# A change to a kernel

A Trainium2 kernel in raw Bass. Each change is traced through the code before it is run; then its result is given, and at the end why.

## The inputs

From the reference program:

~~~python
D_MODEL = 1024
BATCH = 1
SEQ = 512
DEPTH = 1
HEAD_DIM = 64
ATTN_HEADS = 8
ATTN_WIDTH = ATTN_HEADS * HEAD_DIM
ROPE_DIM = HEAD_DIM // 4
ROPE_THETA = 500000.0
DILATED_PATTERNS = ((128, 1), (512, 4), (2048, 16))
HG_HEADS = 4
HG_EXPAND = 128
HG_VDIM = 128
HG_KDIM = HG_HEADS * HG_EXPAND
HG_WIDTH = HG_HEADS * HG_VDIM
HG_CHUNK = 64
MIX_WIDTH = ATTN_WIDTH + HG_WIDTH
IN_SIZES = (ATTN_WIDTH, ATTN_WIDTH, ATTN_WIDTH, HG_KDIM, HG_KDIM, HG_WIDTH, HG_WIDTH)
IN_COLS = sum(IN_SIZES)
D_FF = 2816
EPS = 1e-6
NEG_INF = -1e30
DEPTH_2 = 2
N_HEADS = 8
N_KV = 2
HPG = N_HEADS // N_KV
ATTN_W = N_HEADS * HEAD_DIM
KV_W = N_KV * HEAD_DIM
CONV_CH = D_MODEL - ATTN_W
CONV_W = 3
D_MIX = ATTN_W + CONV_CH
CMP_BLOCK = 32
CMP_STRIDE = 16
CMP_HIDDEN = 256
SEL_BLOCK = 64
SEL_TOPN = 16
WINDOW = 512
WIN_QBLOCK = 128
SEL_QCHUNK = 64
N_EXPERTS = 8
TOP_K = 2
D_FF_EXPERT = 1408
N_DENSE = (DEPTH_2 + 1) // 2
N_MOE = DEPTH_2 // 2
ALPHA = (2 * DEPTH_2) ** 0.25
LN_EPS = 1e-5
def setup_inputs(seed=0):
    out = dict(first_inputs(seed))
    for name, value in second_inputs(seed + 1).items():
        if name != "x":
            out[name + "_2"] = value
    return out
def setup_inputs(seed=0):
    import zlib
    import numpy as np
    out = dict(_drawn_inputs(seed))
    spreads = {}
    factors = {'ffn1_norm': 3.188,
     'q_norm': 8.0,
     'k_norm': 8.0,
     'hg_out_norm': 4.497,
     'ffn2_norm': 5.525,
     'cmp_pos_2': 5.023,
     'cmp_b1_2': 8.0,
     'cmp_b2_2': 8.0}
    for name, (base, spread) in spreads.items():
        noise = np.random.default_rng([zlib.crc32(name.encode()), seed]).standard_normal(out[name].shape)
        drawn = base * np.exp(spread * noise) if base else spread * noise
        out[name] = jnp.asarray(drawn.astype(out[name].dtype))
    for name, factor in factors.items():
        out[name] = (out[name] * factor).astype(out[name].dtype)
    return out
~~~

## The kernel

This version passes the check below. Parts that the changes do not touch are left out, as marked.

~~~python
from contextlib import ExitStack
import numpy as np
import concourse.bass as bass
from concourse import mybir
F32 = mybir.dt.float32
F32R = mybir.dt.float32r
I32 = mybir.dt.int32
U32 = mybir.dt.uint32
ALU = mybir.AluOpType
ACT = mybir.ActivationFunctionType
AX = mybir.AxisListType
P = 128
S = 512
NT = S // P
D = 1024
KD = D // P
FF = 2816 // P
FF_PARTS = (12, 10)
HD = 64
# ... lines 20 to 26 left out
CHUNK = 64
# ... lines 28 to 30 left out
NE = 8
# ... lines 32 to 37 stand in the diff
PLAN = 16
NPAD = NCMP + 1
# ... lines 40 to 44 left out
TILE = P * P // P
# ... lines 46 to 52 stand in the diff
ITEM = 16 * TILE
IDENT, ONES_D, ONES_H, ROT, HMASK, LESS_D = (P * i for i in range(6))
NCONST = 6 * P
def vector_columns():
    at, col = 0, {}
# ... lines 58 to 73 left out
        for part, n in enumerate(FF_PARTS):
# ... lines 75 to 93 left out
def build(nc, t, out):
    sizes, first = stream_plan()
    with ExitStack() as ctx:
        def sb(name, shape, dt=F32, on=ctx):
            return on.enter_context(nc.sbuf_tensor(name, shape, dt))
        def sem(name):
            return ctx.enter_context(nc.semaphore(name))
        consts = sb("consts", [P, NCONST])
        vecs = sb("vecs", [P, NVEC])
        stack1 = ExitStack()
        xT = sb("xT", [P, KD, S], on=stack1)
        xh = sb("xh", [P, KD, S], F32R, on=stack1)
        xl = sb("xl", [P, KD, S], F32R, on=stack1)
        raw = sb("raw", [P, 2, SLOT], on=stack1)
        wh = sb("wh", [P, 2, SLOT], F32R, on=stack1)
# ... lines 109 to 113 left out
            silu_t = sb("silu_t", [P, 2, S], on=ffn_scope)
# ... lines 115 to 169 left out
        with ExitStack() as moe:
# ... lines 171 to 173 left out
            xtok = sb("xtok", [P, NT, D], on=moe)
            raw_m = sb("raw_m", [P, RAWS, 2 * D], on=moe)
            wmh = sb("wmh", [P, SPLITS, 2 * D], F32R, on=moe)
            wml = sb("wml", [P, SPLITS, 2 * D], F32R, on=moe)
            lastrow = sb("lastrow", [P, 2 * D], on=moe)
            xrow = sb("xrow", [P, D], on=moe)
            xrow_t = sb("xrow_t", [TAIL, D], on=moe)
            xg_hi = sb("xg_hi", [P, KD, P], F32R, on=moe)
            xg_lo = sb("xg_lo", [P, KD, P], F32R, on=moe)
            xg_tail = sb("xg_tail", [P, KD, TAIL], on=moe)
            sil = sb("sil", [P, 2, 256], on=moe)
            sil_tail = sb("sil_tail", [P, 2, HD], on=moe)
            hm_tail = sb("hm_tail", [P, 3, P], on=moe)
# ... lines 187 to 215 stand in the diff
        def vec(name):
            at, n = VCOL[name]
            return vecs[:, at:at + n]
        raw_loaded = [sem("raw_loaded0"), sem("raw_loaded1")]
        hi_ready, lo_ready, item_done, evac_done = (sem(n) for n in ("hi_ready", "lo_ready", "item_done", "evac_done"))
        consts_loaded, vecs_loaded, stored = sem("consts_loaded"), sem("vecs_loaded"), sem("stored")
        x_loaded = [sem(f"x_loaded{i}") for i in range(KD)]
        raw_first, hi_first, lo_first = sem("raw_first"), sem("hi_first"), sem("lo_first")
# ... lines 224 to 227 left out
        act_chain, dve_chain = sem("act_chain"), sem("dve_chain")
        n_sum, n_sq, n_stat, n_rstd, n_out, n_mean, n_ctr, n_bias = (sem(n) for n in (
            "n_sum", "n_sq", "n_stat", "n_rstd", "n_out", "n_mean", "n_ctr", "n_bias"))
        RMS = {"ffn1": 0, "mix": 1, "ffn2": 2}
        RMS_GAIN = {"ffn1": "ffn1_norm", "mix": "mix_norm", "ffn2": "ffn2_norm"}
        LN = {"ln_in": 0, "ln1_0": 1, "ln2_0": 2, "ln1_1": 3}
# ... lines 234 to 246 left out
        split_base, at = {}, 0
# ... lines 248 to 251 left out
        def by_part(ap, part):
            return ap.rearrange("p (m k c) -> p m k c", m=2, c=TILE)[:, :, 4 * part:4 * part + 4]
# ... lines 254 to 275 left out
        LATE_FIRST = (4, 5, 6, 7, 0, 1, 2, 3)
# ... lines 277 to 285 left out
        def flat(ap):
            return ap.rearrange("p a s -> p (a s)")
# ... lines 288 to 604 left out
            def copy(s):
                c, i = unit1(s)
                if s >= 4:
                    act.wait_ge(b_pv, s // 2 - 1)
                for g in range(2):
                    act.wait_ge(b_turned, 2 * s + g + 1)
                    nc.scalar.copy(pt1[:, (s // 2) % 2, 0:i + 1, g, s % 2],
                                   ps[:, 4 + g, 0:(i + 1) * P].rearrange("p (j q) -> p j q", q=P)).then_inc(b_copied, 1)
# ... lines 613 to 761 left out
        CACC, CSCORE, KEYS = 4, 4, 2
# ... lines 763 to 948 left out
            def copy(s):
                t, i, b, c = unit_of(s)
                if s >= 4:
                    act.wait_ge(b_pv, u0 // 2 + s // 2 - 1)
                for g in range(2):
                    act.wait_ge(b_turned, 2 * (u0 + s) + g + 1)
                    nc.scalar.copy(pt2[:, (s // 2) % 2, 0:i + 1, g, s % 2],
                                   ps[:, 4 + g, 0:(i + 1) * P].rearrange("p (j q) -> p j q", q=P)).then_inc(b_copied, 1)
# ... lines 957 to 986 left out
        def dve_mixer(dve, chain, l):
# ... lines 988 to 1147 left out
            for s in range(STEPS + 4):
# ... lines 1149 to 1170 left out
                for c in range(4):
                    if s == chunk_end(8 + c) + 3:
                        dve.wait_ge(x_hi, base + c + 1)
                        nc.vector.tensor_tensor(conv_part(wl, c), cy[:, c], conv_part(wh, c).bitcast(F32), ALU.subtract).then_inc(x_lo, 1)
        def cs_flat(g):
            return cs[:, g].rearrange("p i c n -> p (i c n)")
        m_turned, m_rows, m_logits, m_logits_out, m_folded, m_pair, m_pair_exp, m_picked, m_ranks, m_list = (sem(n) for n in (
# ... lines 1178 to 1190 stand in the diff
        NP_AT = PLAN - 1
        at = 0
        tab = {}
        for name, width in MTAB:
# ... lines 1195 to 1203 stand in the diff
        def ways(j):
            return 4 if j < 2 else 3
        def moe_size(n):
            n %= NI
            return 8 * up_size(n // 2) if n < UPS else D * min(2, FE - 2 * (n - UPS))
        def sp_moe(sp):
# ... lines 1210 to 1213 left out
            sp.wait_ge(evac_done, len(sizes))
            for n in range(RAWS):
                load(0, n)
            sp.dma_start(lastrow[:], t["lastrow"].to_broadcast([P, 2 * D])).then_inc(lastrow_loaded, 16)
            for tt in range(NT):
# ... lines 1219 to 1225 stand in the diff
                sp.wait_ge(e_done, n - RAWS + 1)
                load(0, n)
            sp.wait_ge(m_list, 1)
            passes = sp.value_load(plan[0:1, 0, NP_AT:NP_AT + 1], min_val=NE, max_val=NE + EXTRA)
            with sp.Fori(0, passes - 1) as q:
                expert = sp.value_load(plan[0:1, 1, bass.ds(q + 1, 1)], min_val=0, max_val=NE - 1)
                for n in range(NI):
                    sp.wait_ge(e_done, q * NI + (NI + n - RAWS + 1))
                    load(expert, n)
            for tt in range(NT):
                sp.wait_ge(f_row, tt + 1)
                sp.dma_start(out[tt * P:(tt + 1) * P], xtok[:, tt]).then_inc(stored, 16)
# ... lines 1238 to 1256 stand in the diff
                gather_next(p)
                pool.wait_ge(y_cleared, 16 * 2 * NT)
                pool.wait_ge(e_y_act, p + 2)
                pool.wait_ge(e_y_dve, p + 1)
# ... lines 1261 to 1272 left out
        def pe_moe(pe):
# ... lines 1274 to 1289 left out
            for tt in range(NT):
                mm = nc.tensor.matmul(ps[:, 5, tt * NE:(tt + 1) * NE], logits_t[:, tt * P:(tt + 1) * P], fold, start=True, stop=True)
            mm.then_inc(m_folded, 1)
# ... lines 1293 to 1314 stand in the diff
                if part:
                    for k in range(KD):
# ... lines 1317 to 1325 stand in the diff
                pe.wait_ge(y_added, 4 * (tt // 2) + 4)
                for half in range(2):
                    nc.tensor.matmul(ps[:, AT_BANK[tt] + half], ident, xtok[:, tt, half * S:(half + 1) * S], start=True, stop=False)
            def one_pass(p, final):
# ... lines 1330 to 1348 left out
                def up_full(n):
# ... lines 1350 to 1356 stand in the diff
                        cols = slice(2 * w * k, 2 * w * (k + 1))
                        dst = ps[:, grp % 2, 0:2 * w]
                        nc.tensor.matmul(dst, xg_hi[:, kk], wmh[:, n % SPLITS, cols], start=(kk == 0), stop=False)
                        nc.tensor.matmul(dst, xg_hi[:, kk], wml[:, n % SPLITS, cols], start=False, stop=False)
                        mm = nc.tensor.matmul(dst, xg_lo[:, kk], wmh[:, n % SPLITS, cols], start=False, stop=(kk == KD - 1))
# ... lines 1362 to 1369 stand in the diff
                    nc.tensor.transpose(ps[:, 5, 0:rows], hm_tail[0:rows, j], ident[0:rows, 0:rows]).then_inc(e_turn, 1)
# ... lines 1371 to 1396 left out
                for n in range(0, UPS, 4):
# ... lines 1398 to 1401 left out
                    up_tail(n).then_inc(e_done, 1)
                    up_tail(n + 1).then_inc(e_done, 1)
                    up_tail(n + 2)
# ... lines 1405 to 1412 stand in the diff
                if not final:
                    turn_x(p + 1, 0)
                down_tail(UPS).then_inc(e_done, 1)
                down_tail(UPS + 1).then_inc(e_done, 1)
# ... lines 1417 to 1454 left out
        def act_moe(act, chain):
# ... lines 1456 to 1460 left out
            nc.scalar.activation(pair[:, 0], pair[:, 0], ACT.Exp).then_inc(m_pair_exp, 1)
            def split(p, n, ahead=0):
                act.wait_ge(e_raw[n % RAWS], ((p + ahead) * (NI // RAWS) + (n // RAWS + 1)) * 16)
                if not (isinstance(p, int) and n < SPLITS):
# ... lines 1465 to 1472 stand in the diff
                    nc.scalar.copy(xg_tail.rearrange("p k c -> p (k c)"), ps[:, 2, 0:KD * TAIL]).then_inc(e_xtail, 1)
# ... lines 1474 to 1481 stand in the diff
                def silu(grp):
                    w, rows = up_size(grp), 32 * ways(grp // 2)
                    act.wait_ge(e_done, p * NI + (2 * grp + 2))
# ... lines 1485 to 1523 left out
                nc.scalar.activation(mv[:, tt, 3:4], mv[:, tt, 2:3], ACT.Exp, scale=-0.5).then_inc(f_rstd, 1)
# ... lines 1525 to 1532 stand in the diff
            for tt in range(NT):
# ... lines 1534 to 1540 left out
            nc.vector.tensor_tensor(pair[:, 0], top[:, :, 1], top[:, :, 0], ALU.subtract).then_inc(m_pair, 1)
            wide = [P, NT, NE]
            iota_b = iota8.unsqueeze(1).to_broadcast(wide)
# ... lines 1544 to 1589 stand in the diff
            chain.then(nc.vector.tensor_tensor_scan(over[:, 1], ones[0:1, 0:more], over[:, 0], 0.0, ALU.mult, ALU.add))
            chain.then(nc.vector.tensor_tensor(over[:, 2], over[:, 0], over[:, 1], ALU.mult))
            wide = [1, EXTRA, more]
            turn = iota[0:1, 1:1 + EXTRA].unsqueeze(2).to_broadcast(wide)
            chain.then(nc.vector.tensor_tensor(match[:, 0], over[:, 2:3].to_broadcast(wide), turn, ALU.is_equal))
            for rowno, value in ((0, iota[0:1, NE:NE + more]), (1, over[:, 3])):
                chain.then(nc.vector.tensor_tensor(match[:, 1], match[:, 0], value.unsqueeze(1).to_broadcast(wide), ALU.mult))
# ... lines 1597 to 1619 stand in the diff
                def glu(grp):
                    w, j, b = up_size(grp), grp // 2, grp % 2
                    ng = ways(j)
                    dve.wait_ge(e_silu, p * 6 + (grp + 1))
# ... lines 1624 to 1628 left out
                def hidden(j):
                    dve.wait_ge(e_ghi, p * 3 + (j + 1))
                    n = ways(j)
                    cols = slice(4 * j, 4 * j + n)
                    nc.vector.tensor_tensor(gg_lo[:, cols].rearrange("p k c -> p (k c)"), ps[:, 4, 0:n * P],
# ... lines 1634 to 1647 stand in the diff
                        dve.wait_ge(y_added, 4 * part + 2)
                    for tt in (2 * part, 2 * part + 1):
                        if c:
                            ins = nc.vector.tensor_tensor(xtok[:, tt], xtok[:, tt], yin[:, tt % 2, c], ALU.add)
                        else:
# ... lines 1653 to 1663 stand in the diff
# ... lines 1664 to 1674 left out
                    if n + 2 < NI:
                        split(p, n + 2)
                    elif not final:
# ... lines 1678 to 1694 stand in the diff
                one_pass(p, False)
            one_pass(dve.value_load(plan[0:1, 1, NP_AT:NP_AT + 1], min_val=NE - 1, max_val=NE + EXTRA - 1), True)
# ... lines 1697 to 1713 left out
        def _(sp):
# ... lines 1715 to 1720 stand in the diff
                        sp.wait_ge(lo_ready, n - 1)
# ... lines 1722 to 1727 stand in the diff
# ... lines 1728 to 1766 left out
            def then(self, ins):
                self.n += 1
                ins.then_inc(self.s, 1)
                self.eng.wait_ge(self.s, self.n)
        @block.gpsimd
        def _(pool):
# ... lines 1773 to 1808 left out
            def norm_bias(name):
                pool.wait_ge(x_lo, split_base[name] + KD)
                for c in range(KD):
                    nc.gpsimd.tensor_scalar(xT[:, c], xT[:, c], vec(LN_AFFINE[name][1])[:, c:c + 1], None, ALU.add).then_inc(n_bias, 1)
            def mixer_tables(l):
# ... lines 1814 to 1819 stand in the diff
# ... lines 1820 to 1830 left out
# ... lines 1831 to 1839 stand in the diff
                at, i = 8 * RMS[name], c if i is None else i
                if i >= 4:
                    act.wait_ge(r_sum, at + i - 3)
                elif at:
                    act.wait_ge(r_sum, at)
                nc.scalar.activation(sq[:, i % 4], xT[:, c], ACT.Square).then_inc(r_sq, 1)
# ... lines 1846 to 1921 left out
            def out_items(l, norm):
# ... lines 1923 to 1926 left out
# ... lines 1927 to 1942 stand in the diff
                n = first["inh"] + j
# ... lines 1944 to 1976 left out
        def _(dve):
            chain = Chain(dve, dve_chain)
            def rms_lo(name, c, i=None):
                dve.wait_ge(x_hi, split_base[name] + (c if i is None else i) + 1)
                nc.vector.scalar_tensor_tensor(xl[:, c], xT[:, c], vec(RMS_GAIN[name])[:, c:c + 1], xh[:, c].bitcast(F32),
                                               ALU.mult, ALU.subtract).then_inc(x_lo, 1)
# ... lines 1983 to 2110 left out
            def out_items(l, norm_name):
                for j in range(4):
# ... lines 2113 to 2117 left out
                    if j == 0:
# ... lines 2119 to 2133 stand in the diff
                slot = n % 2
# ... lines 2135 to 2170 left out
        def _(pe):
# ... lines 2172 to 2325 left out
            def ffn(name, split, ups, norm=None):
                for part, count in enumerate(FF_PARTS):
                    columns(f"{name}_up{part}", count, KD, xh, xl, x_lo, split_base[split],
                            order=LATE_FIRST if name == "ffn2" and part == 0 else None,
# ... lines 2330 to 2335 stand in the diff
            for tt in range(NT):
# ... lines 2337 to 2366 left out
        cols = slice(starts[grp], starts[grp + 1])
# ... lines 2368 to 2372 left out
    rows = wd[:, np.array(order).reshape(-1)].reshape(NE, FE, P, D)
# ... lines 2374 to 2379 left out
    consts = np.zeros((P, NCONST), np.float32)
# ... lines 2381 to 2406 left out
    tok = np.arange(NT)[None, :, None] * P + p[:, :, None]
# ... lines 2408 to 2411 left out
def lay_out(i):
# ... lines 2413 to 2419 left out
        at, n = VCOL[name]
# ... lines 2421 to 2469 left out
    t["ffn3_up"] = up_layout(i["ffn_wg_2"][0], i["ffn_wu_2"][0])
# ... lines 2471 to 2484 stand in the diff
    t["moe"] = expert_layout(i["moe_wg_2"][0], i["moe_wu_2"][0], i["moe_wd_2"][0])
# ... lines 2486 to 2497 left out
~~~

## The check

Each version is built for the chip and then run in the instruction-level simulator with its race detector on. The run must end, and the outputs must be finite and agree with the reference within bounds. A version can fail by a data race, a semaphore race, a deadlock, NaN or inf, wrong values, a read of memory that it has not written, or a refusal by the build. The simulator fills memory that was never written with NaN and refuses most reads of bytes that still belong to an earlier tile.

## Change 1, to the kernel above

~~~diff
--- before.py
+++ after.py
@@ -32,6 +32,8 @@
 FE = 1408 // P
 CAP = 160
 WIDE = 256
+ROOM = 640
+UNIT = 20
 TAIL = CAP - P
 BLOCKS = -(-S // CAP)
 EXTRA = (2 * S - NE) // CAP
@@ -46,7 +48,7 @@
 UPS = 12
 NI = UPS + 6
 RAWS, SPLITS = 6, 3
-MTAB = (("iota", WIDE), ("upper", P), ("ones", P), ("iota8", NE), ("fold", NE), ("ids", NT), ("empty", 2), ("stretch", 2),
+MTAB = (("iota", WIDE), ("upper", P), ("ones", P), ("iota8", NE), ("fold", NE), ("entries", NT * 8), ("stretch", 2),
         ("shift", 2), ("router", KD * 32),
         ("tokens", S))
 SLOT = 24 * TILE
@@ -187,29 +189,28 @@
             gg_tail = sb("gg_tail", [P, 3, P], on=moe)
             y_rows = sb("y_rows", [P, D], on=moe)
             y_tail = sb("y_tail", [P, 256], on=moe)
-            pick = sb("pick", [P, NT, WIDE], on=moe)
+            pick = sb("pick", [P, NT, CAP], on=moe)
             mtab = sb("mtab", [P, sum(w for _, w in MTAB)], on=moe)
             logits_t = sb("logits_t", [P, S], on=moe)
             rt = sb("rt", [P, 6, NT * NE], on=moe)
             top_at = sb("top_at", [P, NT, NE], U32, on=moe)
             pair = sb("pair", [P, 4, NT], on=moe)
-            picked = sb("picked", [P, NT, NE], on=moe)
-            tables = sb("tables", [P, NE, NT, 2], on=moe)
-            ranks = sb("ranks", [P, BLOCKS * NE, NT], on=moe)
+            picked = sb("picked", [P, NT + 1, NE], on=moe)
             rank_col = sb("rank_col", [P, NT], on=moe)
-            pcol = sb("pcol", [P, NT, 4], on=moe)
-            gidx = sb("gidx", [P, 2], U32, on=moe)
+            slot_f = sb("slot_f", [P, NT, 2], on=moe)
+            slot_at = sb("slot_at", [P, NT, 2], U32, on=moe)
+            found = sb("found", [P, 2, 4], on=moe)
             sidx = sb("sidx", [P, 2], U32, on=moe)
-            nxt = sb("nxt", [P, 3, 2], on=moe)
+            nxt = sb("nxt", [P, 2, 2], on=moe)
             cur = sb("cur", [P, 2], on=moe)
             over = sb("over", [1, 4, (BLOCKS - 1) * NE], on=moe)
             match = sb("match", [1, 2, EXTRA, (BLOCKS - 1) * NE], on=moe)
-            plan_f = sb("plan_f", [1, 2, PLAN], on=moe)
-            plan = sb("plan", [1, 2, PLAN], I32, on=moe)
+            plan_f = sb("plan_f", [1, 3, PLAN], on=moe)
+            plan = sb("plan", [1, 3, PLAN], I32, on=moe)
             bn = sb("bn", [P, NT, 2, 6], on=moe)
             yin = sb("yin", [P, 2, 2, D], on=moe)
             onehot = sb("onehot", [P, 2, S], on=moe)
-            at_row = sb("at_row", [P, 3, 2], on=moe)
+            at_row = sb("at_row", [P, 2, 2], on=moe)
             mv = sb("mv", [P, NT, 4], on=moe)
         ps = ctx.enter_context(nc.psum_tensor("ps", [P, 8, S], F32))
         ident = consts[:, IDENT:IDENT + P]
@@ -1178,13 +1179,14 @@
             "m_turned", "m_rows", "m_logits", "m_logits_out", "m_folded", "m_pair", "m_pair_exp", "m_picked", "m_ranks", "m_list"))
         tables3, rows_stored = sem("tables3"), sem("rows_stored")
         e_raw = [sem(f"e_raw{i}") for i in range(RAWS)]
-        e_hi, e_lo, e_done, e_pick, e_index, e_gidx, e_gather, e_xturn, e_xhi, e_xlo, e_xtail = (sem(n) for n in (
-            "e_hi", "e_lo", "e_done", "e_pick", "e_index", "e_gidx", "e_gather", "e_xturn", "e_xhi", "e_xlo", "e_xtail"))
-        e_silu, e_glu, e_turn, e_ghi, e_gtail, e_glo, e_next, e_sidx, e_y_act, e_y_dve, e_scatter, e_stored = (sem(n) for n in (
-            "e_silu", "e_glu", "e_turn", "e_ghi", "e_gtail", "e_glo", "e_next", "e_sidx", "e_y_act", "e_y_dve", "e_scatter", "e_stored"))
-        e_cols, e_empty, e_wide, e_ready = sem("e_cols"), sem("e_empty"), sem("e_wide"), sem("e_ready")
+        e_hi, e_lo, e_done, e_pick, m_slots, e_found, e_gather, e_xturn, e_xhi, e_xlo, e_xtail = (sem(n) for n in (
+            "e_hi", "e_lo", "e_done", "e_pick", "m_slots", "e_found", "e_gather", "e_xturn", "e_xhi", "e_xlo", "e_xtail"))
+        e_silu, e_glu, e_turn, e_ghi, e_gtail, e_glo, m_entered, e_sidx, e_y_act, e_y_dve, e_scatter, e_stored = (sem(n) for n in (
+            "e_silu", "e_glu", "e_turn", "e_ghi", "e_gtail", "e_glo", "m_entered", "e_sidx", "e_y_act", "e_y_dve", "e_scatter", "e_stored"))
+        m_cleared, e_wide, e_ready = sem("m_cleared"), sem("e_wide"), sem("e_ready")
         lastrow_loaded, e_row = sem("lastrow_loaded"), sem("e_row")
         y_loaded = sem("y_loaded")
+        FIRST_PARTS = ((0, 1, 2), (3, 4, 5), (6, 7))
         AT_BANK = (0, 4, 2, 6)
         f_sum, f_stat, f_rstd, f_row = sem("f_sum"), sem("f_stat"), sem("f_rstd"), sem("f_row")
         y_cleared, y_zero, y_added, f_part = sem("y_cleared"), sem("y_zero"), sem("y_added"), sem("f_part")
@@ -1195,9 +1197,12 @@
             tab[name] = mtab[:, at:at + width]
             at += width
         iota, upper, ones, iota8, fold = (tab[n] for n in ("iota", "upper", "ones", "iota8", "fold"))
+        entries = tab["entries"].rearrange("p (t c a) -> p t c a", t=NT, c=2)
         router = tab["router"].rearrange("p (k e) -> p k e", e=32)
         rows_dram = nc.dram_tensor("token_rows", [S, D], F32, kind="Internal").ap()
         y_dram = nc.dram_tensor("expert_rows", [2 * S + CAP + 8, D], F32, kind="Internal").ap()
+        slots_dram = nc.dram_tensor("slot_rows", [NE * ROOM, 4], F32, kind="Internal").ap()
+        slot_units = slots_dram.rearrange("(a b) c -> a (b c)", b=UNIT)
         y_quarters = y_dram.rearrange("r (g c) -> (r g) c", g=4)
         def up_size(grp):
             return 256 if grp < 4 else 192
@@ -1219,7 +1224,7 @@
                 sp.wait_ge(m_rows, 2 * tt + 2)
                 sp.dma_start(rows_dram[tt * P:(tt + 1) * P], xtok[:, tt]).then_inc(rows_stored, 16)
             sp.wait_ge(y_zero, 1)
-            sp.wait_ge(e_gather, 32)
+            sp.wait_ge(e_xturn, 3)
             for part in range(2 * NT):
                 sp.dma_start(y_dram[part * P:(part + 1) * P], yin[:, 0, 0]).then_inc(y_cleared, 16)
             for n in range(RAWS, NI):
@@ -1238,19 +1243,35 @@
             sp.wait_ge(stored, 16 * NT)
         def pool_moe(pool):
             def gather():
-                pool.indirect_dma_start(xrow[:], None, rows_dram, bass.IndirectOffsetOnAxis(ap=gidx[:, 0:1], axis=0)).then_inc(e_gather, 16)
+                pool.indirect_dma_start(xrow[:], None, rows_dram, bass.IndirectOffsetOnAxis(ap=found[:, 0, 1:2].bitcast(U32), axis=0)).then_inc(e_gather, 16)
                 pool.indirect_dma_start(xrow_t[:], None, rows_dram,
-                                        bass.IndirectOffsetOnAxis(ap=gidx[0:TAIL, 1:2], axis=0)).then_inc(e_gather, 16)
+                                        bass.IndirectOffsetOnAxis(ap=found[0:TAIL, 1, 1:2].bitcast(U32), axis=0)).then_inc(e_gather, 16)
+            def find(unit):
+                rows = slot_units[bass.ds(unit, CAP // UNIT)].rearrange("a (b c) -> (a b) c", c=4)
+                pool.dma_start(found[:, 0], rows[0:P]).then_inc(e_found, 16)
+                for g in range(4):
+                    pool.dma_start(found[32 * g:32 * g + 32, 1], rows[P:CAP]).then_inc(e_found, 16)
             def gather_next(p):
-                pool.wait_ge(e_gidx, p + 2)
-                pool.wait_ge(e_xturn, p * 2 + 2)
+                unit = pool.value_load(plan[0:1, 2, bass.ds(p + 1, 1)], min_val=0, max_val=NE * ROOM // UNIT - CAP // UNIT)
+                pool.wait_ge(e_sidx, p + 1)
+                pool.wait_ge(e_xturn, p * 2 + 3)
+                pool.sem_inc(e_ready, 1)
+                find(unit)
+                pool.wait_ge(e_found, p * 80 + 160)
                 pool.sem_inc(e_ready, 1)
                 gather()
             pool.wait_ge(evac_done, len(sizes))
+            pool.wait_ge(n_bias, KD * (LN["ln1_1"] + 1))
             nc.gpsimd.memset(yin[:, 0, 0], 0.0).then_inc(y_zero, 1)
-            pool.wait_ge(e_gidx, 1)
+            pool.wait_ge(m_cleared, 16)
+            pool.wait_ge(m_slots, 1)
+            for tt in range(NT):
+                for c in range(2):
+                    pool.indirect_dma_start(slots_dram, bass.IndirectOffsetOnAxis(ap=slot_at[:, tt, c:c + 1], axis=0),
+                                            entries[:, tt, c], None).then_inc(m_entered, 16)
+            pool.wait_ge(m_entered, 16 * 2 * NT)
+            find(0)
             pool.wait_ge(rows_stored, 16 * NT)
-            gather()
             pool.wait_ge(m_list, 1)
             passes = pool.value_load(plan[0:1, 0, NP_AT:NP_AT + 1], min_val=NE, max_val=NE + EXTRA)
             with pool.Fori(0, passes - 1) as p:
@@ -1293,22 +1314,22 @@
             for b in range(4, 8):
                 turn_rows(b)
             pe.wait_ge(m_picked, 1)
-            for tt in range(NT + 1):
-                for s in range(tt + 1 if tt < NT else NT):
-                    mm = nc.tensor.matmul(ps[:, 6, tt * NE:(tt + 1) * NE], upper if s == tt else ones, picked[:, s],
-                                          start=(s == 0), stop=(s == min(tt, NT - 1)))
+            counted = flat(picked)
+            nc.tensor.matmul(ps[:, 6, 0:(NT + 1) * NE], upper, counted, start=True, stop=False)
+            for tt in range(1, NT + 1):
+                mm = nc.tensor.matmul(ps[:, 6, tt * NE:(NT + 1) * NE], ones, counted[:, 0:(NT + 1 - tt) * NE], start=False, stop=(tt == NT))
             mm.then_inc(m_ranks, 1)
-            def index(p):
-                pe.wait_ge(e_pick, p + 1)
-                if not isinstance(p, int):
-                    pe.wait_ge(e_gtail, p * 3 - 2)
-                for part in range(2):
+            for _ in range(2):
+                nc.tensor.matmul(ps[:, 7], ident, consts[:, 0:S], start=True, stop=True)
+            def place_x(part):
+                for k in FIRST_PARTS[part]:
+                    at = (k - FIRST_PARTS[part][0]) * CAP
                     for tt in range(NT):
-                        mm = nc.tensor.matmul(ps[:, 5, P + 4 * part:P + 4 * part + 4], pick[:, tt, part * P:(part + 1) * P],
-                                              pcol[:, tt], start=(tt == 0), stop=(tt == NT - 1))
-                mm.then_inc(e_index, 1)
+                        mm = nc.tensor.matmul(ps[:, part, at:at + CAP], xtok[:, tt, k * P:(k + 1) * P], pick[:, tt],
+                                              start=(tt == 0), stop=(tt == NT - 1))
+                mm.then_inc(e_xturn, 1)
             def turn_x(p, part):
-                pe.wait_ge(e_gather, p * 32 + 32)
+                pe.wait_ge(e_gather, p * 32)
                 for k in range(4):
                     mm = nc.tensor.transpose(ps[:, part, k * P:(k + 1) * P],
                                              xrow[:, (4 * part + k) * P:(4 * part + k + 1) * P], ident)
@@ -1317,9 +1338,10 @@
                         mm = nc.tensor.transpose(ps[:, 2, k * TAIL:(k + 1) * TAIL], xrow_t[:, k * P:(k + 1) * P],
                                                  ident[0:TAIL, 0:TAIL])
                 mm.then_inc(e_xturn, 1)
-            index(0)
-            turn_x(0, 0)
-            turn_x(0, 1)
+            pe.wait_ge(e_pick, 1)
+            pe.wait_ge(m_rows, 8)
+            for part in range(3):
+                place_x(part)
             pe.wait_ge(m_list, 1)
             passes = pe.value_load(plan[0:1, 0, NP_AT:NP_AT + 1], min_val=NE, max_val=NE + EXTRA)
             def residual(tt):
@@ -1350,7 +1372,7 @@
                     grp, half = n // 2, n % 2
                     w = up_size(grp)
                     if n == 0:
-                        pe.wait_ge(e_xlo, p * 2 + 2)
+                        pe.wait_ge(e_xlo, p * 2 + 3)
                     pe.wait_ge(e_lo, p * NI + (n + 1))
                     for k in range(4):
                         kk = 4 * half + k
@@ -1362,8 +1384,6 @@
                     return mm
                 def turn_hidden(j):
                     pe.wait_ge(e_glu, p * 6 + (2 * j + 2))
-                    if j == 1 and not final:
-                        pe.wait_ge(e_next, p + 2)
                     for g in range(ways(j)):
                         nc.tensor.transpose(ps[:, 4, g * P:(g + 1) * P], hm[:, 4 * j + g], ident)
                     rows = 32 * ways(j)
@@ -1405,8 +1425,6 @@
                     up_tail(n + 3)
                     up_full(n + 2).then_inc(e_done, 1)
                     up_full(n + 3).then_inc(e_done, 1)
-                    if n == 4 and not final:
-                        index(p + 1)
                 down_full(UPS)
                 down_full(UPS + 1)
                 turn_hidden(2)
@@ -1465,8 +1483,16 @@
                     act.wait_ge(e_done, (p + ahead) * NI + (n - SPLITS + 1))
                 cols = slice(0, moe_size(n))
                 nc.scalar.copy(wmh[:, n % SPLITS, cols], raw_m[:, n % RAWS, cols]).then_inc(e_hi, 1)
+            def first_x(part):
+                chunks = FIRST_PARTS[part]
+                act.wait_ge(e_xturn, part + 1)
+                src = ps[:, part, 0:len(chunks) * CAP].rearrange("p (k c) -> p k c", c=CAP)
+                ins = nc.scalar.copy(xg_tail[:, chunks[0]:chunks[-1] + 1], src[:, :, P:CAP])
+                if part == 2:
+                    ins.then_inc(e_xtail, 1)
+                nc.scalar.copy(xg_hi[:, chunks[0]:chunks[-1] + 1], src[:, :, 0:P]).then_inc(e_xhi, 1)
             def x_hi_part(p, part):
-                act.wait_ge(e_xturn, p * 2 + (part + 1))
+                act.wait_ge(e_xturn, p * 2 + (part + 2))
                 dst = xg_hi[:, 4 * part:4 * part + 4].rearrange("p k c -> p (k c)")
                 nc.scalar.copy(dst, ps[:, part]).then_inc(e_xhi, 1)
                 if part:
@@ -1474,8 +1500,8 @@
             split(0, 0)
             split(0, 1)
             act.sem_inc(e_y_act, 1)
-            x_hi_part(0, 0)
-            x_hi_part(0, 1)
+            for part in range(3):
+                first_x(part)
             act.wait_ge(m_list, 1)
             passes = act.value_load(plan[0:1, 0, NP_AT:NP_AT + 1], min_val=NE, max_val=NE + EXTRA)
             def one_pass(p, final):
@@ -1525,8 +1551,7 @@
         def dve_moe(dve, chain):
             dve.wait_ge(m_logits, 1)
             nc.vector.tensor_copy(logits_t[:], ps[:, 4]).then_inc(m_logits_out, 1)
-            nc.vector.memset(pcol.rearrange("p t (a b) -> p t a b", b=2)[:, :, 1, 1:2], 1.0)
-            nc.vector.tensor_copy(pcol[:, :, 1], tab["ids"])
+            nc.vector.memset(picked[:, NT], 0.0)
             dve.wait_ge(m_folded, 1)
             chain.then(nc.vector.tensor_copy(rt[:, 0], ps[:, 5, 0:NT * NE]))
             lg, top = (rt[:, i].rearrange("p (t e) -> p t e", e=NE) for i in (0, 1))
@@ -1544,46 +1569,37 @@
             is1, is2 = (rt[:, i].rearrange("p (t e) -> p t e", e=NE) for i in (3, 4))
             nc.vector.tensor_tensor(is1, iota_b, at[:, :, 0:1].to_broadcast(wide), ALU.is_equal)
             chain.then(nc.vector.tensor_tensor(is2, iota_b, at[:, :, 1:2].to_broadcast(wide), ALU.is_equal))
-            nc.vector.tensor_tensor(picked[:], is1, is2, ALU.add).then_inc(m_picked, 1)
+            nc.vector.tensor_tensor(picked[:, 0:NT], is1, is2, ALU.add).then_inc(m_picked, 1)
             dve.wait_ge(m_pair_exp, 1)
             chain.then(nc.vector.tensor_scalar(pair[:, 1], pair[:, 0], 1.0, None, ALU.add))
             chain.then(nc.vector.reciprocal(pair[:, 2], pair[:, 1]))
             chain.then(nc.vector.tensor_tensor(pair[:, 3], pair[:, 0], pair[:, 2], ALU.mult))
-            by_token = tables[:, :, :, 1].rearrange("p e t -> p t e")
-            nc.vector.scalar_tensor_tensor(by_token, is2, float(S), tab["ids"].unsqueeze(2).to_broadcast(wide), ALU.mult, ALU.add)
-            chain.then(nc.vector.tensor_tensor(is1, is1, pair[:, 2].unsqueeze(2).to_broadcast(wide), ALU.mult))
-            chain.then(nc.vector.tensor_tensor(is2, is2, pair[:, 3].unsqueeze(2).to_broadcast(wide), ALU.mult))
-            chain.then(nc.vector.tensor_tensor(tables[:, :, :, 0].rearrange("p e t -> p t e"), is1, is2, ALU.add))
+            for c in range(2):
+                ins = nc.vector.tensor_copy(entries[:, :, c, 0], pair[:, 2 + c])
             dve.wait_ge(m_ranks, 1)
-            chain.then(nc.vector.scalar_tensor_tensor(rt[:, 5], ps[:, 6, 0:NT * NE], 1.0,
-                                                      picked.rearrange("p t e -> p (t e)"), ALU.add, ALU.mult))
-            for r in range(BLOCKS):
-                ins = nc.vector.tensor_scalar(ranks[:, r * NE:(r + 1) * NE].rearrange("p e t -> p t e"),
-                                              rt[:, 5].rearrange("p (t e) -> p t e", e=NE), -1.0 - r * CAP, None, ALU.add)
-            chain.then(ins)
-            def choose(p, row, expert):
-                nc.vector.tensor_copy(pcol.rearrange("p t (a b) -> p t a b", b=2)[:, :, :, 0],
-                                      tables[:, expert].rearrange("p o t a -> p (o t) a"))
-                nc.vector.tensor_copy(rank_col[:], ranks[:, row].rearrange("p o t -> p (o t)")).then_inc(e_cols, 1)
-                dve.wait_ge(e_cols, p + 1)
-                for tt in range(NT):
-                    ins = nc.vector.tensor_scalar(pick[:, tt], iota, rank_col[:, tt:tt + 1], None, ALU.is_equal)
-                ins.then_inc(e_pick, 1)
-            def indices(p):
-                dve.wait_ge(e_index, p + 1)
-                found = ps[:, 5, P:P + 8].rearrange("p (b c) -> p b c", b=2)
-                nc.vector.tensor_copy(gidx[:], found[:, :, 1]).then_inc(e_gidx, 1)
-                nc.vector.tensor_copy(nxt[:, 0], found[:, :, 0])
-                nc.vector.tensor_tensor(nxt[:, 1], found[:, :, 3], tab["empty"], ALU.mult).then_inc(e_empty, 1)
-                dve.wait_ge(e_empty, p + 1)
-                nc.vector.tensor_tensor(nxt[:, 1], nxt[:, 1], found[:, :, 2], ALU.add).then_inc(e_next, 1)
-            choose(0, slice(0, 1), slice(0, 1))
+            before = ps[:, 6, 0:NT * NE].rearrange("p (t e) -> p t e", e=NE)
+            chain.then(nc.vector.scalar_tensor_tensor(rank_col[:], before[:, :, 0], 1.0, picked[:, 0:NT, 0], ALU.add, ALU.mult))
+            for tt in range(NT):
+                ins = nc.vector.tensor_scalar(pick[:, tt], iota[:, 1:CAP + 1], rank_col[:, tt:tt + 1], None, ALU.is_equal)
+            ins.then_inc(e_pick, 1)
+            home = rt[:, 5].rearrange("p (t e) -> p t e", e=NE)
+            chain.then(nc.vector.scalar_tensor_tensor(home, iota_b, float(ROOM), before, ALU.mult, ALU.add))
+            nc.vector.tensor_tensor(is1, is1, home, ALU.mult)
+            chain.then(nc.vector.tensor_tensor(is2, is2, home, ALU.mult))
+            nc.vector.tensor_reduce(slot_f[:, :, 0], is1, AX.X, ALU.add)
+            chain.then(nc.vector.tensor_reduce(slot_f[:, :, 1], is2, AX.X, ALU.add))
+            nc.vector.tensor_copy(slot_at[:], slot_f[:]).then_inc(m_slots, 1)
+            def split(p, n, ahead=0):
+                dve.wait_ge(e_hi, (p + ahead) * NI + (n + 1))
+                cols = slice(0, moe_size(n))
+                nc.vector.tensor_tensor(wml[:, n % SPLITS, cols], raw_m[:, n % RAWS, cols], wmh[:, n % SPLITS, cols].bitcast(F32),
+                                        ALU.subtract).then_inc(e_lo, 1)
+            split(0, 0)
             chain.then(nc.vector.memset(plan_f[:], 0.0))
             for r in range(1, BLOCKS):
                 nc.vector.tensor_scalar(over[:, 0, (r - 1) * NE:r * NE], ps[0:1, 6, NT * NE:(NT + 1) * NE], float(r * CAP),
                                         None, ALU.is_gt)
                 nc.vector.tensor_copy(over[:, 3, (r - 1) * NE:r * NE], iota8[0:1])
-            indices(0)
             nc.vector.tensor_copy(plan_f[:, 0, 0:NE], iota8[0:1])
             chain.then(nc.vector.tensor_copy(plan_f[:, 1, 0:NE], iota8[0:1]))
             more = (BLOCKS - 1) * NE
@@ -1597,23 +1613,26 @@
                 chain.then(nc.vector.tensor_reduce(plan_f[:, rowno, NE:NE + EXTRA], match[:, 1], AX.X, ALU.add))
             chain.then(nc.vector.tensor_scalar(plan_f[:, 0, NP_AT:NP_AT + 1], over[:, 1, more - 1:more], float(NE), None, ALU.add))
             chain.then(nc.vector.tensor_scalar(plan_f[:, 1, NP_AT:NP_AT + 1], plan_f[:, 0, NP_AT:NP_AT + 1], -1.0, None, ALU.add))
+            chain.then(nc.vector.scalar_tensor_tensor(plan_f[:, 2], plan_f[:, 1], float(ROOM // UNIT - 1),
+                                                      plan_f[:, 0], ALU.mult, ALU.add))
             nc.vector.tensor_copy(plan[:], plan_f[:]).then_inc(m_list, 1)
-            def split(p, n, ahead=0):
-                dve.wait_ge(e_hi, (p + ahead) * NI + (n + 1))
-                cols = slice(0, moe_size(n))
-                nc.vector.tensor_tensor(wml[:, n % SPLITS, cols], raw_m[:, n % RAWS, cols], wmh[:, n % SPLITS, cols].bitcast(F32),
-                                        ALU.subtract).then_inc(e_lo, 1)
+            def first_x(part):
+                chunks = FIRST_PARTS[part]
+                dve.wait_ge(e_xhi, part + 1)
+                cols = slice(chunks[0], chunks[-1] + 1)
+                src = ps[:, part, 0:len(chunks) * CAP].rearrange("p (k c) -> p k c", c=CAP)
+                nc.vector.tensor_tensor(xg_lo[:, cols], src[:, :, 0:P], xg_hi[:, cols].bitcast(F32), ALU.subtract).then_inc(e_xlo, 1)
             def x_lo_part(p, part):
-                dve.wait_ge(e_xhi, p * 2 + (part + 1))
+                dve.wait_ge(e_xhi, p * 2 + (part + 2))
                 cols = slice(4 * part, 4 * part + 4)
                 nc.vector.tensor_tensor(xg_lo[:, cols].rearrange("p k c -> p (k c)"), ps[:, part],
                                         xg_hi[:, cols].rearrange("p k c -> p (k c)").bitcast(F32), ALU.subtract).then_inc(e_xlo, 1)
-            split(0, 0)
-            split(0, 1)
             dve.sem_inc(e_stored, 1)
             dve.sem_inc(e_glo, 1)
-            x_lo_part(0, 0)
-            x_lo_part(0, 1)
+            for part in range(3):
+                first_x(part)
+                if part == 1:
+                    split(0, 1)
             dve.wait_ge(m_list, 1)
             passes = dve.value_load(plan[0:1, 0, NP_AT:NP_AT + 1], min_val=NE, max_val=NE + EXTRA)
             def one_pass(p, final):
@@ -1634,14 +1653,15 @@
                                             gg_hi[:, cols].rearrange("p k c -> p (k c)").bitcast(F32), ALU.subtract).then_inc(e_glo, 1)
                 def chain_row(ins, i):
                     ins.then_inc(e_row, 1)
-                    dve.wait_ge(e_row, p * 3 + (i + 1))
+                    dve.wait_ge(e_row, p * 2 + (i + 1))
                 def current():
                     dve.wait_ge(e_stored, p + 1)
-                    dve.wait_ge(e_next, p + 1)
-                    nc.vector.tensor_copy(cur[:], nxt[:, 0])
-                    nc.vector.tensor_tensor(nxt[:, 2], nxt[:, 1], tab["stretch"], ALU.mult).then_inc(e_wide, 1)
+                    dve.wait_ge(e_found, p * 80 + 80)
+                    nc.vector.tensor_copy(cur[:], found[:, :, 0])
+                    nc.vector.tensor_copy(nxt[:, 0], found[:, :, 2])
+                    nc.vector.tensor_tensor(nxt[:, 1], found[:, :, 2], tab["stretch"], ALU.mult).then_inc(e_wide, 1)
                     dve.wait_ge(e_wide, p + 1)
-                    nc.vector.tensor_tensor(sidx[:], nxt[:, 2], tab["shift"], ALU.add).then_inc(e_sidx, 1)
+                    nc.vector.tensor_tensor(sidx[:], nxt[:, 1], tab["shift"], ALU.add).then_inc(e_sidx, 1)
                 def add_rows(part, c):
                     dve.wait_ge(y_loaded, 64 * (part + 1))
                     if c:
@@ -1653,11 +1673,10 @@
                             ins = nc.vector.scalar_tensor_tensor(xtok[:, tt], xtok[:, tt], ALPHA, yin[:, tt % 2, c], ALU.mult, ALU.add)
                         ins.then_inc(y_added, 1)
                 def place():
-                    chain_row(nc.vector.tensor_tensor(at_row[:, 0], nxt[:, 1], tab["empty"], ALU.subtract), 0)
-                    chain_row(nc.vector.tensor_scalar(at_row[:, 1], at_row[:, 0], float(S), -float(S), ALU.is_ge, ALU.mult), 1)
-                    chain_row(nc.vector.tensor_tensor(at_row[:, 2], at_row[:, 0], at_row[:, 1], ALU.add), 2)
+                    chain_row(nc.vector.tensor_scalar(at_row[:, 0], nxt[:, 0], float(S), -float(S), ALU.is_ge, ALU.mult), 0)
+                    chain_row(nc.vector.tensor_tensor(at_row[:, 1], nxt[:, 0], at_row[:, 0], ALU.add), 1)
                     for part in range(2):
-                        nc.vector.tensor_scalar(onehot[:, part], tab["tokens"], at_row[:, 2, part:part + 1], None, ALU.is_equal)
+                        nc.vector.tensor_scalar(onehot[:, part], tab["tokens"], at_row[:, 1, part:part + 1], None, ALU.is_equal)
                 for n in range(NI):
                     if n % 2 == 0 and 2 <= n <= UPS:
                         glu(n // 2 - 1)
@@ -1678,17 +1697,9 @@
                         split(p, n + 2 - NI, 1)
                     if n == 15 and final:
                         add_rows(1, 1)
-                    if n == 3 and not final:
-                        row = dve.value_load(plan[0:1, 0, bass.ds(p + 1, 1)], min_val=0, max_val=BLOCKS * NE - 1)
-                        expert = dve.value_load(plan[0:1, 1, bass.ds(p + 1, 1)], min_val=0, max_val=NE - 1)
-                        choose(p + 1, bass.ds(row, 1), bass.ds(expert, 1))
                     if n == 5:
                         current()
                         place()
-                    if n == 8 and not final:
-                        dve.wait_ge(e_gather, p * 32 + 32)
-                        dve.wait_ge(e_sidx, p + 1)
-                        indices(p + 1)
                 dve.wait_ge(e_done, p * NI + NI)
                 nc.vector.tensor_scalar(y_rows[:, S:D], ps[:, 7], cur[:, 0:1], None, ALU.mult).then_inc(e_y_dve, 1)
             with dve.Fori(0, passes - 1) as p:
@@ -1715,6 +1726,8 @@
             for part in range(2):
                 sp.dma_start(by_part(raw[:, 0, 0:ITEM], part), by_part(t["ffn1_up"][0], part)).then_inc(
                     raw_loaded[0] if part else raw_first, 16)
+            for c in range(4, KD):
+                sp.dma_start(xT[:, c], t["xT"][:, c]).then_inc(x_loaded[c], 16)
             def load_items(n0, count, size, source):
                 def step(n, slot, half, j):
                     if not (isinstance(n, int) and n < 2):
@@ -1722,6 +1735,8 @@
                     at = source[j] if isinstance(j, int) else source[bass.ds(j, 1)].rearrange("o p c -> (o p) c")
                     if not (isinstance(n, int) and n == 0):
                         sp.dma_start(raw[:, slot, 0:size], at).then_inc(raw_loaded[slot], 16)
+                    if isinstance(n, int) and n == 1:
+                        sp.dma_start(consts[:], t["consts"]).then_inc(consts_loaded, 16)
                 item_loop(sp, n0, count, step)
             def load_ffn(name):
                 at = 0
@@ -1814,6 +1829,8 @@
                 pool.dma_start(mask2[:], t["mask2"]).then_inc(tables2, 16)
                 pool.dma_start(cmask[:], t["cmask"]).then_inc(tables2, 16)
                 pool.dma_start(cmpw[:], t[f"cmpw{l}"]).then_inc(tables2, 16)
+                if l == 0:
+                    pool.dma_start(slots_dram, t["slots"]).then_inc(m_cleared, 16)
             sum_squares("ffn2")
             for l, name in enumerate(("ln_in", "ln2_0")):
                 norm_sums(name, first[f"ffn{l + 2}_down1"] + 3)
@@ -1831,9 +1848,8 @@
         def _(act):
             chain = Chain(act, act_chain)
             act.dma_start(vecs[:], t["vecs"]).then_inc(vecs_loaded, 16)
-            for c in range(KD):
+            for c in range(4):
                 act.dma_start(xT[:, c], t["xT"][:, c]).then_inc(x_loaded[c], 16)
-            act.dma_start(consts[:], t["consts"]).then_inc(consts_loaded, 16)
             def rms_hi(name, c):
                 nc.scalar.activation(xh[:, c], xT[:, c], ACT.Copy, scale=vec(RMS_GAIN[name])[:, c:c + 1]).then_inc(x_hi, 1)
             def rms_square(name, c, i=None):
@@ -1927,16 +1943,11 @@
                 norm_hi(norm, n)
             act.preload_act_table_set(LN_EXP)
             act.wait_ge(vecs_loaded, 16)
-            for part in range(2):
-                for c in range(4 * part, 4 * part + 4):
-                    act.wait_ge(x_loaded[c], 16)
-                    rms_hi("ffn1", c)
-                    if c % 4 == 0:
-                        act.wait_ge(raw_loaded[0] if part else raw_first, 16)
-                        nc.scalar.copy(by_part(wh[:, 0, 0:ITEM], part), by_part(raw[:, 0, 0:ITEM], part)).then_inc(
-                            hi_ready if part else hi_first, 1)
-                    if c:
-                        rms_square("ffn1", c - 1)
+            for c in range(KD):
+                act.wait_ge(x_loaded[c], 16)
+                rms_hi("ffn1", c)
+                if c:
+                    rms_square("ffn1", c - 1)
             rms_square("ffn1", KD - 1)
             ffn("ffn1", 0, "mix")
             for j in range(8):
@@ -2119,15 +2130,19 @@
                         dve.wait_ge(n_bias, KD * (2 * l - 1))
                     add_to_x(n, j % 2, j, ALPHA, 1.0)
                 norm(norm_name, n)
+            chain.then(nc.vector.memset(silu_t[:, 0], 0.0))
             dve.wait_ge(vecs_loaded, 16)
             for part in range(2):
                 for c in range(4 * part, 4 * part + 4):
-                    rms_lo("ffn1", c)
                     if c % 4 == 0:
+                        dve.wait_ge(raw_loaded[0] if part else raw_first, 16)
+                        nc.vector.tensor_copy(by_part(wh[:, 0, 0:ITEM], part), by_part(raw[:, 0, 0:ITEM], part)).then_inc(
+                            hi_ready if part else hi_first, 1)
                         dve.wait_ge(hi_ready if part else hi_first, 1)
                         nc.vector.tensor_tensor(by_part(wl[:, 0, 0:ITEM], part), by_part(raw[:, 0, 0:ITEM], part),
                                                 by_part(wh[:, 0, 0:ITEM].bitcast(F32), part), ALU.subtract).then_inc(
                                                     lo_ready if part else lo_first, 1)
+                    rms_lo("ffn1", c)
             ffn("ffn1", 0, 1.0, 0.5, "mix")
             for j in range(8):
                 n = first["inh"] + j
@@ -2330,6 +2345,9 @@
                             rms=name if name in RMS and part == 0 else None)
                     columns(f"{name}_down{part}", 4, count, ah, al, hidden_lo, ups, norm=norm if part else None)
                     ups += count
+            pe.wait_ge(dve_chain, 1)
+            for _ in range(6):
+                nc.tensor.matmul(ps[:, 7], silu_t[:, 0, 0:P], silu_t[:, 0], start=True, stop=True)
             ffn("ffn1", "ffn1", 0)
             columns("inh", 6, KD, xh, xl, x_lo, split_base["mix"], rms="mix")
             pe.wait_ge(r_rstd, 2)
@@ -2471,14 +2489,19 @@
     t["ffn3_down0"] = column_layout(i["ffn_wd_2"][0][:cut])
     t["ffn3_down1"] = column_layout(i["ffn_wd_2"][0][cut:])
     q, tok = np.arange(P), np.arange(P)[:, None] + P * np.arange(NT)[None, :]
-    empty = np.stack([2 * S + q, 2 * S + P + q % 32], axis=1)
+    entries = np.zeros((P, NT, 2, 4), np.float32)
+    entries[..., 1] = tok[:, :, None].astype(np.uint32).view(np.float32)
+    entries[..., 2] = tok[:, :, None] + S * np.arange(2)
+    slots = np.zeros((NE, ROOM, 4), np.float32)
+    slots[:, :, 2] = 2 * S + np.arange(ROOM) % CAP
+    t["slots"] = slots.reshape(NE * ROOM, 4)
     stretch = np.stack([q * 0 + 1, q * 0 + 4], axis=1)
     router = np.zeros((P, KD, 32), np.float32)
     router[:, :, 0:NE] = i["moe_router_2"][0].reshape(KD, P, NE).transpose(1, 0, 2)
-    parts = {"iota": np.broadcast_to(np.concatenate([q, P + q % 32]), (P, WIDE)), "upper": q[:, None] < q[None, :],
+    parts = {"iota": np.broadcast_to(np.arange(WIDE), (P, WIDE)), "upper": q[:, None] < q[None, :],
              "ones": np.ones((P, P)), "iota8": np.broadcast_to(np.arange(NE), (P, NE)),
-             "fold": q[:, None] % 32 == np.arange(NE)[None, :], "ids": tok, "empty": -empty, "stretch": stretch,
-             "shift": empty * stretch + np.stack([q * 0, q // 32], axis=1), "router": router.reshape(P, KD * 32),
+             "fold": q[:, None] % 32 == np.arange(NE)[None, :], "entries": entries.reshape(P, NT * 8), "stretch": stretch,
+             "shift": np.stack([q * 0, q // 32], axis=1), "router": router.reshape(P, KD * 32),
              "tokens": np.broadcast_to(np.arange(S), (P, S))}
     t["mtab"] = np.concatenate([np.asarray(parts[n], np.float32) for n, _ in MTAB], axis=1)
     t["lastrow"] = np.stack([i["ln2_g_2"][1], i["ln2_b_2"][1]]).reshape(1, 2 * D)
~~~

### Trace

**Step 1. Hunks in order.**
- Constants: `ROOM = 640`, `UNIT = 20`. MTAB drops `ids` and `empty`, adds `entries` (32 columns).
- Allocations: `pick` narrows to CAP, `picked` gains a block, `tables`, `ranks`, `pcol`, `gidx` go. `slot_f`, `slot_at`, `found` come, `plan` gains a row, `nxt` and `at_row` lose one.
- Semaphores: `m_slots`, `e_found`, `m_entered`, `m_cleared` replace four.
- DRAM: `slot_rows` [5120, 4].
- SP: the y clearing waits for `e_xturn` 3.
- Pool: scatter of entries, `find`, new `gather_next`.
- PE: prefix ranks in bank 6, two warm matmuls in bank 7, `place_x` into banks 0 to 2, `index` removed.
- ACT and DVE: `first_x`, shifted counts, new slot arithmetic, earlier `split(0, 0)`.
- Start: half of xT and consts move to SP, item 0's high half moves from ACT to DVE, six PE warm matmuls.
- Host tables.

**Step 2. Ranks.** `counted` is [P, 40]. The first matmul has start=True over all 40 columns, so every column's bit is set. For tt=1 the output is blocks 1..4 with input blocks 0..3; for tt=4 it is block 4 with input block 0. Block b receives upper·picked[b] plus ones·picked[0..b-1]. Block 4 is the total, since `memset(picked[:, NT], 0.0)` precedes the `m_picked` increment on DVE. Columns 0:32 never see stop=True of their own; the Trainium skill says `last_mm` has no observable effect on hardware.

**Step 3. Slots.** `home` is 640·e + before. `is1` and `is2` are one-hot, so the reductions give unique slots. An expert has at most 512 tokens, below 640. `home` is rt row 5, separate from rows 3 and 4. Each operation has at most one PSUM input. The `chain.then` calls separate dependent operations.

**Step 4. First tokens.** `rank_col` is 0 or 1..160 and beyond; `iota[:, 1:CAP + 1]` matches 1..160 now that iota is `np.arange(WIDE)`. `place_x` gives [128 features, 160] per chunk; three chunks use 480 columns, within a 512-column bank. Each group ends before the next start in that bank. xtok is complete by `pe.wait_ge(m_rows, 8)`.

**Step 5. Is bank 7 free for the two matmuls before that wait?** `turn_rows` has its banks left out. Ranks already went to bank 6 with only `m_picked` awaited, and logits and fold used 4 and 5. That does not establish bank 7's state. The printed lines show no reader of it here.

**Step 6. Entries.** Column 1 holds uint32 token bits, viewed as float, which only DMAs move. Column 0 is written by DVE before `m_slots`. Column 2 is tok + 512c. Pool waits `m_cleared` 16 before scattering, then `m_entered` 128 = 8·16. That is the full total, so sharing one semaphore is sound. Every table row was loaded, so `find` meets no unwritten byte.

**Step 7. Does the plan address the right rows?** Row 0 is 8r+e and row 1 is e. Row 2 is 31e + 8r + e = 32e + 8r, times 20 = 640e + 160r. The maximum, 224+24=248, equals the declared maximum. `CAP // UNIT` is 8 units, 160 rows; strides merge, 20·4=80.

**Step 8. Counts by pass.** `find` adds 16+64=80. For p=0 Pool waits 160 after the second find; DVE waits 80 in `current`. The second find cannot start before `e_sidx` 1, which follows DVE's reads of `found`. The offsets in column 1 are free once `e_xturn` reaches 2p+3, because PE waited `e_gather` 32p first. At p=1 that is 5 = 3+2. `turn_x(1, ...)` waits 32, the first gather. `x_hi_part(1, 0)` waits 4, `x_lo_part(1, 1)` waits e_xhi 5, `up_full` waits e_xlo 5. The last pass finds its 80(p+1) from the previous gather_next. No cycle among these waits: find needs current(p), and current(p) itself waits for find(p) and the earlier store. Printed lines show no waiter on the second `e_ready` increment.

**Step 9. Scatter ids.** sidx is id·(1,4) + (0, q//32), with empties 1024 + j%160. In `place`, an empty id less 512 is at least 512, matching no token. `chain_row` runs twice per pass, matching `p * 2 + (i + 1)`.

**Step 10. PSUM sharing in first_x.** ACT reads bank `part` and increments `e_xhi` with its last copy; DVE then reads that bank. PE is on later banks or waiting. `e_xtail` fires before the last ACT read of bank 2, but `up_full(0)` waits for e_xlo 3; whether a tail matmul comes earlier is left out.

**Step 11. Aliasing and earlier writes.** Scratch shrinks by about 2 KB, so `yin` slides. Pool's memset now waits for the biases: 8·4=32, consistent with three earlier LN names. `split(0, 0)` on DVE follows `m_ranks`, issued by PE after `turn_rows`, and matmuls complete in order, so old operands are released.

**Step 12. Start.** SP loads xT 4..7 under their own semaphores. consts goes after item 1, which has no wait. PE waits `dve_chain` 1, raised by the memset of `silu_t[:, 0]`; later writers of silu_t follow later PE items.

**Step 13. Can another increment meet `dve.wait_ge(hi_ready, 1)`?** Formerly ACT raised hi_ready for item 0 and later items in order. Now DVE raises it for item 0 while ACT, presumably, raises it for item 1. ACT first passes `rms_square("ffn1", KD - 1)`, which waits r_sum 4 from Pool. If Pool's fourth sum follows PE's use of item 0's second part, lo_ready orders the two; if it comes earlier, the wait can be met early and DVE would read wh before its copy lands. Pool's order is left out, so this stays open.

**Step 14. Weighing.** Slot arithmetic, counts and table contents agree over first, middle and last passes. The riskiest new access is the read of slot rows into `found`, closed by `pool.wait_ge(m_entered, 16 * 2 * NT)` and, for reuse, `pool.wait_ge(e_sidx, p + 1)`. The remaining doubts are the hi_ready pair and bank 7, neither proven by printed lines. The forecast is a pass, with a semaphore race as the chief alternative.

Verdict before the run: it passes the check (chance of passing: 66 in 100).

### Result

The version failed with a semaphore race.

~~~text
SemaphoreRace: Activation (I-1431) increments semaphore 102:hi_ready from 1 to 2 and is not ordered after DVE (I-3712)'s wait for it >= 1, which can be met by DVE (I-3710) (incremented it to 1) and also by this update: on hardware the wait may pass after either.
~~~

## Trying a fix

Step 13 of the trace found this: I-3712 is the wait of DVE on `hi_ready` for 1, I-3710 its own increment, and I-1431 the rise from 1 to 2 by Activation, likely for item 1. A repair must put that rise after I-3710; one wait on `act` does it, leaving all counts.

~~~diff
--- before.py
+++ after.py
@@ -1950,4 +1950,5 @@
                     rms_square("ffn1", c - 1)
             rms_square("ffn1", KD - 1)
+            act.wait_ge(hi_ready, 1)
             ffn("ffn1", 0, "mix")
             for j in range(8):
~~~

Before `ffn`, only DVE has raised `hi_ready`, so the new wait can be met by nothing else, and each later rise by Activation follows the increment that the DVE wait counts. A deadlock is unlikely: the DVE copy needs `raw_loaded[0]` and `x_hi` of the first four chunks, all issued earlier. Counts and space stay the same. The remaining risk is a second fault in the expert part, such as bank 7 or the doubled `e_ready`, hidden by this early stop. Chance of passing: 82 in 100.

The patched version passed the check.

The pass confirms that the wait on `act` removes the race and brings no deadlock in the simulator; the patched version was not run on a chip. It cures the fault: Activation's later increments now follow the one that DVE's wait counts. It gives up any overlap of Activation's first `ffn` work with DVE's part 1 copy. That the rise belongs to item 1 was a guess at left-out lines. The try said that a repair must put the rise after I-3710, which is too strong: DVE could also wait on a semaphore that Activation never raises, with the later waits on `hi_ready` changed to match. The other hunks passed only together.

## Why change 1 failed

For a wait for at least a count, an increment that it did not count is safe when ordered after the wait, or after the increments that it counted; this is a settled rule of how the check treats semaphores. Before the change ACT alone raised `hi_ready` in the start code and, likely, for the later items, so its own program order put each later increment after the one for item 0. After the change DVE makes the increment for item 0, and ACT's increment from 1 to 2 is ordered neither after it nor after DVE's wait.

On a chip, an early ACT increment would let the `subtract` start behind the copy with no effective wait. The Trainium skill says a same-engine read after write on the Vector engine without a semaphore can read stale data. Whether ACT can really run that early depends on lines left out and was not run, so harm is possible but not shown.

The trace in hindsight. Step 13 reached the exact pair and left it open, and step 14 then let it weigh less than the agreeing counts. Step 13 named ACT's wait on `r_sum` and took Pool's fourth sum as a possible order, but showed no line tying that sum to item 0. The printed ACT start, after the change, waits only on `vecs_loaded` and `x_loaded[c]`, with `rms_square` waiting on `r_sum`. No printed line there has ACT wait for DVE's part 1 copy or for DVE's wait, and that lack was the fault to forecast.

Step 1 miscounted the semaphores: the diff removes five (`e_index`, `e_gidx`, `e_next`, `e_cols`, `e_empty`), not four, which has no bearing on this failure.

Step 14's other doubt, the two warm matmuls on bank 7, stands unchanged in the patched version, so it was no fault for this check.

To carry over. When the work of one item moves to another engine while later items stay, list every engine that still increments its semaphore. Each increment that a wait for at least a count does not count, but that can also meet it, needs an order: after the wait, or after the increments that the wait counts.
